# A change to a kernel

A Trainium2 kernel in raw Bass. Each change is traced through the code before it is run; then its result is given, and at the end why.

## The inputs

From the reference program:

~~~python
D_MODEL = 1024
BATCH = 1
SEQ = 512
DEPTH = 1
CHUNK = 64
Q_BLOCK = 128
N_MEM = 256
MIX_WIDTH = D_MODEL
FOX_WIDTH = MIX_WIDTH // 2
HGRN_WIDTH = MIX_WIDTH - FOX_WIDTH
FOX_HEAD_DIM = 64
FOX_HEADS = FOX_WIDTH // FOX_HEAD_DIM
HGRN_KEY_DIM = 128
HGRN_HEADS = HGRN_WIDTH // HGRN_KEY_DIM
HGRN_VAL_DIM = HGRN_WIDTH // HGRN_HEADS
X_HEADS = 4
X_HEAD_DIM = D_MODEL // X_HEADS
D_FF = 4 * D_MODEL
EPS = 1e-6
SPLITS = (FOX_WIDTH, FOX_WIDTH, FOX_WIDTH, FOX_HEADS, HGRN_WIDTH, HGRN_WIDTH, HGRN_WIDTH, HGRN_WIDTH)
IN_COLS = sum(SPLITS)
CONV_CH = D_MODEL
CONV_K = 31
D_INNER = 2 * D_MODEL
HEAD_DIM = 64
N_HEADS = D_INNER // HEAD_DIM
N_GROUPS = 8
HEADS_PER_GROUP = N_HEADS // N_GROUPS
D_STATE = 128
SSM_CONV_K = 4
XBC_CH = D_INNER + 2 * N_GROUPS * D_STATE
FFN_HIDDEN = ((8 * D_MODEL // 3 + 255) // 256) * 256
RMS_EPS = 1e-6
LN_EPS = 1e-5
OFF_Z = 2 * CONV_CH
OFF_XBC = OFF_Z + D_INNER
OFF_DT = OFF_XBC + XBC_CH
OFF_GATE = OFF_DT + N_HEADS
def setup_inputs(seed=0):
    out = dict(first_inputs(seed))
    for name, value in second_inputs(seed + 1).items():
        if name != "x":
            out[name + "_2"] = value
    return out
def setup_inputs(seed=0):
    import zlib
    import numpy as np
    out = dict(_drawn_inputs(seed))
    spreads = {}
    factors = {'hgrn_lb_logits': 7.492,
     'hgrn_norm_g': 4.696,
     'norm_x_g': 8.0,
     'norm_mem_g': 8.0,
     'gate_b_2': 8.0,
     'glu_b_2': 5.726,
     'conv_dw_b_2': 3.191,
     'conv_ln_b_2': 6.3,
     'conv_pw_b_2': 3.911,
     'ssm_conv_b_2': 2.914,
     'norm_ff_g': 8.0}
    for name, (base, spread) in spreads.items():
        noise = np.random.default_rng([zlib.crc32(name.encode()), seed]).standard_normal(out[name].shape)
        drawn = base * np.exp(spread * noise) if base else spread * noise
        out[name] = jnp.asarray(drawn.astype(out[name].dtype))
    for name, factor in factors.items():
        out[name] = (out[name] * factor).astype(out[name].dtype)
    return out
~~~

## The kernel

This version passes the check below. Parts that the changes do not touch are left out, as marked.

~~~python
from contextlib import ExitStack
import concourse.bass as bass
from concourse import mybir
import numpy as np
P = 128
S = 512
D = 1024
KT = D // P
TT = S // P
NMEM = 256
MT = NMEM // P
EPS = 1e-6
LN_EPS = 1e-5
NEG = -1.0e30
HG = 4
LEVELS = 8
FH = 8
FD = 64
XH = 4
XD = 256
FF1 = 4096
CONV_K = 31
SK = 4
GROUPS = 8
HPG = 4
NSH = GROUPS * HPG
# ... lines 27 to 29 left out
STRIP = KT * P
# ... lines 31 to 35 left out
ALU = mybir.AluOpType
ACT = mybir.ActivationFunctionType
AX_X = mybir.AxisListType.X
def stream():
    at, out = {}, []
    def add(name, items):
        at[name] = len(out)
        out.extend(items)
# ... lines 44 to 74 left out
def group_strips(g):
    return [("xs", 2 * g), ("xs", 2 * g + 1), ("bm", g), ("cm", g), ("z", 2 * g), ("z", 2 * g + 1)]
AT, STREAM = stream()
NS = len(STREAM)
NS_FULL = AT["down2"]
VEC = [("mix_g", 8), ("mem_g", 8), ("x_g", 8), ("ff_g", 8), ("final_g", 8), ("pre_g", 8), ("ffn_g", 8),
# ... lines 81 to 87 left out
NVEC = _n
CONST = [("ones", P), ("ident", P), ("tri", P), ("neg", P), ("lev", LEVELS * P), ("reset", S), ("eps", 2)]
# ... lines 90 to 93 left out
NCONST = _n
# ... lines 95 to 111 left out
ARENA = 15366
LAST_BLOCK = 2
def val(c, i, per):
    return c if i is None else i * per + c
FILL = {(t, l): 1 + 3 * t + n for t in range(HG) for n, l in enumerate((4, "hs", "ho"))}
def block_kernel(nc, xT, memT, weights, weights6, vectors, consts, scratch, spill, outT):
    with ExitStack() as ctx:
        def sb(name, shape, dt=F32):
            return ctx.enter_context(nc.sbuf_tensor(name, shape, dt))
        sems = {}
        def sem(name):
            if name not in sems:
                sems[name] = ctx.enter_context(nc.semaphore(name))
            return sems[name]
        h = sb("h", [P, KT * S])
        XA = (sb("XAh", [P, KT * S], F32R), sb("XAl", [P, KT * S], F32R))
        NRAW = 2
# ... lines 129 to 142 left out
        with nc.sbuf_tensor("XBh", [P, KT * S], F32R) as xbh, nc.sbuf_tensor("XBl", [P, KT * S], F32R) as xbl:
            XB = (xbh, xbl)
        early = sb("early", [P, 2 * KT * S])
        def carve(base, at, *shape):
            n = int(np.prod(shape))
            a = base[:, at[0]:at[0] + n]
            at[0] += n
            assert at[0] <= (ARENA if base is arena else 2 * KT * S), at[0]
            if len(shape) == 2:
                return a.rearrange("p (a b) -> p a b", a=shape[0])
            if len(shape) == 3:
                return a.rearrange("p (a b c) -> p a b c", a=shape[0], b=shape[1])
            return a
        bank = [ctx.enter_context(nc.psum_tensor(f"bank{s}", [P, S], F32)) for s in range(4)]
        work = [ctx.enter_context(nc.psum_tensor(f"work{s}", [P, S], F32)) for s in range(4)]
        def V(name, t=0, n=1):
            return vec[:, VOFF[name] + t:VOFF[name] + t + n]
        def C(name, t=0):
            return cst[:, COFF[name] + t * P:COFF[name] + (t + 1) * P]
        ones, ident, tri = C("ones"), C("ident"), C("tri")
        reset = cst[:, COFF["reset"]:COFF["reset"] + S]
        def tile(a, n, w=S):
            if isinstance(n, int):
                return a[:, n * S:n * S + w]
            return a[:, bass.ds(n * S, w)]
        def blocks(a):
            return a.rearrange("p (a b) -> p a b", b=P)
# ... lines 170 to 193 left out
        VW = S + CONV_K - 1
# ... lines 195 to 198 left out
        xdt, xde, btok = carve(arena, at, TT, 2 * P), carve(arena, at, 3, 2 * P), carve(arena, at, 3, P)
        zs2 = carve(arena, at, 2, 2, S)
        cbm, Ab, Mm = carve(arena, at, S), carve(arena, at, 2, S), carve(arena, at, 2, S)
        Ss, acs = carve(arena, at, 3, P), carve(arena, at, S)
# ... lines 203 to 207 left out
        dacs = carve(arena, at, 2, TT, NSH)
# ... lines 209 to 211 left out
        def cv(t):
            return vpad[:, t, 0:S]
# ... lines 214 to 216 left out
        s_dte, s_dl = small[:, 64:72], small[:, 72:80]
# ... lines 218 to 224 left out
        HI = {n: KT * k for k, n in enumerate(["in", "mem", "w_out", "xo", "pre", "conv", "mix", "ffn"])}
        XN, SQN, NORM = {}, {}, {}
# ... lines 227 to 237 left out
        def wait_full(eng, key):
            b, n = uses[key]
            eng.wait_ge(wk_done[b], n + 1)
            return work[b]
        def free(ins, key):
            ins.then_inc(wk_free[uses[key][0]], 1)
        def wait_read(eng, key):
            b, n = uses[key]
            eng.wait_ge(wk_free[b], n + 1)
        block = ctx.enter_context(nc.Block())
        @block.tensor
        def _(pe):
            mm, turn = nc.tensor.matmul, nc.tensor.transpose
            def strip(j, X, kts=range(KT), xn=None, i=None, per=4, w=S):
# ... lines 252 to 255 left out
                for n, k in enumerate(kts):
# ... lines 257 to 261 left out
                    last = mm(bank[s][:, 0:w], lo, tile(X[0], k, w), start=False, stop=(n == len(kts) - 1))
                last.then_inc(strip_done, 1)
            def tiles_from(name, n=KT):
                return [XN[name] + k for k in range(n)]
            def work_bank(key, b):
                uses[key] = (b, used[b])
                if used[b]:
                    pe.wait_ge(wk_free[b], used[b])
                used[b] += 1
                return work[b]
            def norm(k, b=3):
                w = work_bank(("norm", k), b)
                pe.wait_ge(ssum_rdy, k + 1)
                mm(w[:, :], ones, ssum[:, :], start=True, stop=True).then_inc(wk_done[b], 1)
            def turn_tile(key, b, src, n=TT):
                w = work_bank(key, b)
                for c in range(n):
                    last = turn(w[:, c * P:(c + 1) * P], src[:, c * P:(c + 1) * P], ident)
                last.then_inc(wk_done[b], 1)
            def turn_values(t):
                pe.wait_ge(sem("hg_raw"), 2 * HG + t + 1)
                turn_tile(("gi", t), t % 2, xt[:, t % 2, :])
# ... lines 284 to 292 left out
            def fox_strip(n):
                strip(AT["fox", n], XA)
                if 3 <= n <= 6:
                    pe.wait_ge(sem("fv_raw"), n - 2)
                    turn_tile(("fv", n - 3), 2, xt[:, (n - 3) % 2, :])
            for t in range(HG):
                for l in range(LEVELS):
# ... lines 300 to 311 left out
                    for c in range(TT):
                        last = mm(w[:, c * P:(c + 1) * P], a[:, c * P:(c + 1) * P], b[:, c * P:(c + 1) * P],
                                  start=True, stop=True)
                    last.then_inc(wk_done[l % 2], 1)
                pe.wait_ge(sem("h_qk"), t + 1)
                turn_tile(("kt", t), 2, hZ[:, 0, :], 3)
# ... lines 318 to 320 left out
                for c in range(3):
                    last = mm(w[:, c * P:(c + 1) * P], hkt[:, c, :], hgi[:, c, t * P:(t + 1) * P],
                              start=True, stop=True)
                last.then_inc(wk_done[3], 1)
                fox_strip(FILL[t, "ho"])
                w = work_bank(("ho", t), 2)
                pe.wait_ge(sem("h_s"), t + 1)
                for c in range(TT):
                    last = mm(w[:, c * P:(c + 1) * P], hgi[:, c, t * P:(t + 1) * P], hattn[:, c * P:(c + 1) * P],
                              start=True, stop=(c == 0))
                    if c:
                        last = mm(w[:, c * P:(c + 1) * P], hS[:, c - 1, :], hZ[:, 2, c * P:(c + 1) * P],
                                  start=False, stop=True)
                last.then_inc(wk_done[2], 1)
                w = work_bank(("hn", t), 3)
                wait_read(pe, ("ho", t))
                mm(w[:, :], ones, sq[:, t % 2, :], start=True, stop=True).then_inc(wk_done[3], 1)
            def nf(hd):
                w = work_bank(("nf", hd), 2)
                if hd == 0:
                    pe.wait_ge(sem("f_neg"), 1)
                mm(w[:, :], ident[0:FH, hd:hd + 1].broadcast_to([FH, P]), fneg[0:FH, :], start=True,
                   stop=True).then_inc(wk_done[2], 1)
            def fox_scores(u):
                hd, i = u // TT, u % TT
                w = work_bank(("fs", u), u % 2)
                po, ft = FD * (hd % 2), hd // 2
                mm(w[:, 0:(i + 1) * P], fq[po:po + FD, ft * S + i * P:ft * S + (i + 1) * P],
                   fk[po:po + FD, ft * S:ft * S + (i + 1) * P], start=True, stop=False)
                mm(w[:, i * P:(i + 1) * P], ident_bf[:, :], neg_bf[:, :], start=False, stop=True)\
                    .then_inc(wk_done[u % 2], 1)
            def fox_out(u):
                hd, i = u // TT, u % TT
                if u % 8 == 0:
                    work_bank(("fo", u // 8), 3)
                po = FD * (hd % 2)
                wait_read(pe, ("ft", u))
                for c in range(i + 1):
                    last = mm(work[3][po:po + FD, i * P:(i + 1) * P], fv[:, c, hd * FD:(hd + 1) * FD],
                              fPT[:, u % 2, c * P:(c + 1) * P], start=(c == 0), stop=(c == i))
                if u % 8 == 7:
                    last.then_inc(wk_done[3], 1)
            def mem_turn(t):
                pe.wait_ge(sem("mv_raw"), t + 1)
                turn_tile(("mv", t), 2, xt[:, t % 2, :], MT)
# ... lines 366 to 394 left out
            def x_scores(u):
                a, i = u // TT, u % TT
                w = work_bank(("xs", u), u % 2)
                if u == 0:
                    pe.wait_ge(sem("xq_rdy"), 1)
                for c in range(2):
                    k = 2 * a + c
                    last = mm(w[:, 0:NMEM], xqf[:, k * S + i * P:k * S + (i + 1) * P],
                              memk[:, k * NMEM:(k + 1) * NMEM], start=(c == 0), stop=(c == 1))
                last.then_inc(wk_done[u % 2], 1)
            def x_out(k):
                a = k // 2
                wait_read(pe, ("xt", TT * a + TT - 1))
                w = work_bank(("xo", k), 3)
                for c in range(MT):
                    last = mm(w[:, :], memv[:, c, k * P:(k + 1) * P], xPT[:, a % 2, c, :],
                              start=(c == 0), stop=(c == MT - 1))
                last.then_inc(wk_done[3], 1)
            x_scores(0)
            x_scores(1)
            for u in range(XH * TT):
# ... lines 416 to 418 left out
                turn_tile(("xt", u), 2, xP[:, u % 4, :], MT)
                if u % 2 and u > TT:
                    x_out((u - 5) // 2)
            x_out(KT - 2)
# ... lines 423 to 442 left out
            for n in range(2 * KT):
                strip(AT["glu"] + n, XA)
            w = work_bank("dacs", 2)
            pe.wait_ge(sem("s_acs"), 1)
            for c in range(TT):
                turn(w[:, c * NSH:(c + 1) * NSH], xt[0:NSH, 1, c * P:(c + 1) * P], ident[0:NSH, 0:NSH])
                last = turn(w[:, (TT + c) * NSH:(TT + c + 1) * NSH], acs[0:NSH, c * P:(c + 1) * P],
                            ident[0:NSH, 0:NSH])
            last.then_inc(wk_done[2], 1)
            def group_turns(g):
                x = xfs[g % 2]
                for q in range(2):
                    pe.wait_ge(sem("g_xf"), 4 * g + q + 1)
                    turn_tile(("x", g, q), q, x[q])
                pe.wait_ge(sem("g_xf"), 4 * g + 4)
                turn_tile(("b", g), 2, x[2], 3)
                w = work_bank(("cb", g), 3)
                for c in range(TT):
                    last = mm(w[:, c * P:(c + 1) * P], x[2][:, c * P:(c + 1) * P], x[3][:, c * P:(c + 1) * P],
                              start=True, stop=True)
                last.then_inc(wk_done[3], 1)
            def pair_states(g, q):
                w = work_bank(("st", g, q), 0)
                wait_read(pe, ("b", g))
                pe.wait_ge(sem("g_xde"), 2 * g + q + 1)
                for c in range(3):
                    last = mm(w[:, c * P:(c + 1) * P], btok[:, c, :], xde[:, c, q * P:(q + 1) * P],
                              start=True, stop=True)
                last.then_inc(wk_done[0], 1)
            def pair_out(g, q):
                w = work_bank(("y", g, q), 1)
                pe.wait_ge(sem("g_cp"), 2 * g + q + 1)
                pe.wait_ge(sem("g_ab"), 2 * g + q + 1)
                for hh in range(2):
                    o = w[hh * 64:(hh + 1) * 64, :]
                    for c in range(TT):
                        last = mm(o[:, c * P:(c + 1) * P], xdt[:, c, q * P + hh * 64:q * P + (hh + 1) * 64],
                                  Mm[:, hh, c * P:(c + 1) * P], start=True, stop=(c == 0))
                        if c:
                            last = mm(o[:, c * P:(c + 1) * P], Ss[:, c - 1, hh * 64:(hh + 1) * 64],
                                      Ab[:, hh, c * P:(c + 1) * P], start=False, stop=True)
                last.then_inc(wk_done[1], 1)
            def group_norm(g):
                w = work_bank(("gn", g), 3)
                pe.wait_ge(sem("g_sq"), g + 1)
                mm(w[:, :], ones, sq[:, 0, :], start=True, stop=False)
                mm(w[:, :], ones, sq[:, 1, :], start=False, stop=True).then_inc(wk_done[3], 1)
            for g in range(-1, GROUPS):
                for k in range(6):
                    if g + 1 < GROUPS:
                        strip(AT["ssd", g + 1, k], XA)
                        for t in OUT0_AT.get(k, []) if g == 4 else []:
                            strip(AT["out0", t], XB, xn=tiles_from("y0") if t == 0 else None)
                    else:
                        strip(AT["gssm"] + k, XA)
                    if g < 0:
                        continue
                    if k == 0:
                        group_turns(g)
                    elif k == 1:
                        pair_states(g, 0)
                        if g:
# ... lines 505 to 511 left out
            strip(AT["gssm"] + 6, XA)
            group_norm(GROUPS - 1)
            strip(AT["gssm"] + 7, XA)
            for n in range(KT):
# ... lines 516 to 541 left out
        def _(sp):
# ... lines 543 to 554 left out
                        .then_inc(raw_ready[u], 16)
            for j in range(2 * turns + 2, NS):
                sp.wait_ge(w_lo, j - 1)
                w = weights[j] if j < NS_FULL else weights6[j - NS_FULL]
                sp.dma_start(raw[j % 2][:, 0:w.shape[1]], w).then_inc(raw_ready[j % 2], 16)
            for n in range(0, KT, 2):
                sp.wait_ge(sem("result"), n + 2)
                sp.dma_start(outT[:, n * S:(n + 2) * S], tile(h, n, 2 * S)).then_inc(sem("stored"), 16)
            sp.wait_ge(sem("stored"), 16 * KT // 2)
        @block.gpsimd
        def _(pool):
            def low(s, r, j, i):
                pool.wait_ge(w_hi, val(j + 1, i, 4))
                nc.gpsimd.tensor_tensor(wl[s][:, :], raw[r][:, :], wh[s][:, :].bitcast(F32), ALU.subtract)\
                    .then_inc(w_lo, 1)
            first = (AT["ssd", 0, 0] + 4) // 4 * 4
            with pool.Fori(0, first // 4) as i:
                for u in range(4):
                    low(u, u % 2, u, i)
            if LAST_BLOCK == 1:
                return
            def decays(g, q):
                n, hd = 2 * g + q, 4 * g + 2 * q
                a4 = Ab.rearrange("p h (c l) -> p h c l", c=TT)
                acol = dacs[:, 1, :, hd:hd + 2].rearrange("p c (h o) -> p h c o", o=1)
                pool.wait_ge(sem("spread"), 16 * (n + 1))
                if n == 0:
                    wait_read(pool, "dacs")
                sub = nc.gpsimd.tensor_tensor
                sub(s_dte.rearrange("p (h c o) -> p h c o", h=2, o=1), a4[:, :, :, P - 1:P], acol, ALU.subtract)
                pool.drain().then_inc(sem("g_dte"), 1)
                sub(Mm.rearrange("p h (c l) -> p h c l", c=TT), a4, acol.broadcast_to([P, 2, TT, P]), ALU.subtract)
                pool.drain()
                nc.gpsimd.tensor_scalar(Mm[:, :, :], Mm[:, :, :], 0.0, None, ALU.min)
                pool.drain().then_inc(sem("g_seg"), 1)
            def decayed_c(g, q):
                pool.wait_ge(sem("g_exp"), 3 * (2 * g + q) + 3)
                pool.wait_ge(sem("g_xf"), 4 * g + 4)
                c = xfs[g % 2][3].rearrange("p (a b) -> p a b", a=1)
                nc.gpsimd.tensor_tensor(Ab[:, :, :], Ab[:, :, :], c.broadcast_to([P, 2, S]), ALU.mult)
                pool.drain().then_inc(sem("g_ab"), 1)
            j = first
            for g in range(-1, GROUPS):
                for k in range(6):
                    at_slot = AT["ssd", g + 1, k] if g + 1 < GROUPS else AT["gssm"] + k
                    at_slot += len(OUT0_AT.get(k, [])) if g == 4 else 0
                    if k in (1, 4) and g >= 0:
                        decayed_c(g, k // 3)
                    while j <= at_slot + 4:
                        low(j % 4, j % 2, j, None)
                        j += 1
                    if k == 5 and g + 1 < GROUPS:
                        decays(g + 1, 0)
                    if k == 2 and g >= 0:
                        decays(g, 1)
            def lows(j, end):
                while j % 4:
                    low(j % 4, j % 2, j, None)
                    j += 1
                with pool.Fori(0, (end - j) // 4) as i:
                    for u in range(4):
                        pool.wait_ge(w_hi, i * 4 + (j + u + 1))
                        nc.gpsimd.tensor_tensor(wl[u][:, :], raw[u % 2][:, :], wh[u][:, :].bitcast(F32), ALU.subtract)\
                            .then_inc(w_lo, 1)
                for n in range(j + (end - j) // 4 * 4, end):
                    low(n % 4, n % 2, n, None)
            lows(j, AT["gu0"] + 4)
            for n in range(KT):
                pool.wait_ge(sem("post_x"), n + 1)
                nc.gpsimd.tensor_tensor(tile(h, n), tile(h, n), xt[:, n % 2, :], ALU.add)
                pool.drain().then_inc(h_upd, 1)
            lows(AT["gu0"] + 4, NS)
        @block.scalar
        def _(act):
            act_ = nc.scalar.activation
            def high(j, i=None, per=4):
                act.wait_ge(raw_ready[j % 2], val(16 * (j // 2 + 1), i, 8 * per))
                act_(wh[j % 4][:, :], raw[j % 2][:, :], ACT.Copy).then_inc(w_hi, 1)
            def step(j, i=None, per=4, last=False):
                if j + 4 < NS and not last:
                    act.wait_ge(strip_done, val(j + 1, i, per))
                    high(j + 4, i, per)
            def square(src, t, k, w=S):
                act.wait_ge(h_upd, k + 1)
                act_(sq[:, t % 2, 0:w], src, ACT.Square).then_inc(sq_done, 1)
            def high_tile(src, g, t, k, w=S):
                act.wait_ge(h_upd, k + 1)
                act_(tile(XA[0], t, w), src, ACT.Identity, scale=g).then_inc(hi_done, 1)
                act_(sq[:, t % 2, 0:w], src, ACT.Square).then_inc(sq_done, 1)
            def root(k, b=3, scale=1.0 / D, eps=EPS, dst=std, w=S):
                ps = wait_full(act, ("norm", k))
                free(act_(dst[:, 0:w], ps[:, 0:w], ACT.Sqrt, bias=eps_ap(eps), scale=scale), ("norm", k))
            def eps_ap(e):
                return cst[:, COFF["eps"] + (0 if e == EPS else 1):COFF["eps"] + (0 if e == EPS else 1) + 1]
# ... lines 649 to 661 left out
            def turned_values(t):
                ps = wait_full(act, ("gi", t))
                free(act_(hgi[:, :, t * P:(t + 1) * P], blocks(ps[:, :]), ACT.Copy), ("gi", t))
# ... lines 665 to 681 left out
            def out_root(t):
                ps = wait_full(act, ("hn", t))
                free(act_(std[:, :], ps[:, :], ACT.Sqrt, bias=eps_ap(EPS), scale=1.0 / P), ("hn", t))
            def fox_step(n):
                step(AT["fox", n])
                if 3 <= n <= 6:
                    ps = wait_full(act, ("fv", n - 3))
                    free(act_(fv[:, :, (n - 3) * P:(n - 2) * P], blocks(ps[:, :]), ACT.Copy), ("fv", n - 3))
            def level_exps(t, l):
                half = 1 << (l - 1)
                e = hE[:, l % 2, :].rearrange("p (n c) -> p n c", c=2 * half)
                act.wait_ge(sem("h_d"), 7 * t + l)
                act_(e[:, :, 0:half], e[:, :, 0:half], ACT.Exp, scale=-1.0)
                act_(e[:, :, half:], e[:, :, half:], ACT.Exp).then_inc(sem("h_e"), 1)
            for t in range(HG):
                if t == 0:
                    level_exps(t, 1)
                for l in range(1, LEVELS):
# ... lines 700 to 703 left out
                    if (t, l) in FILL:
                        fox_step(FILL[t, l])
                        act.wait_ge(sem("gg_raw"), t + 1)
                        act_(tile(hgg, t), tile(hgg, t), ACT.Silu).then_inc(sem("gg_s"), 1)
                    if l == 3 and t:
                        out_root(t - 1)
                    if t == 2 and l == 5:
                        act.wait_ge(sem("f_abs"), 1)
                        act_(xt[0:FH, 0, :], xt[0:FH, 0, :], ACT.Exp, scale=-1.0).then_inc(sem("f_exp"), 1)
                    if t == 2 and l == 7:
                        act.wait_ge(sem("f_one"), 1)
                        act_(xt[0:FH, 1, :], xt[0:FH, 1, :], ACT.Ln).then_inc(sem("f_exp"), 1)
# ... lines 716 to 730 left out
            for t in range(KT):
                high_tile(mem_in[:, t * NMEM:(t + 1) * NMEM], V("mem_g", t), t, SQN["mem"] + t, NMEM)
            def nf(hd):
                ps = wait_full(act, ("nf", hd))
                free(act_(nfb[:, hd % 2, :], ps[:, :], ACT.Copy), ("nf", hd))
            def fox_exp(u):
                n = (u % TT + 1) * P
                act.wait_ge(sem("f_s"), u + 1)
                act_(fS[:, u % 4, 0:n], fS[:, u % 4, 0:n], ACT.Exp, bias=s_nm[:, u % 4:u % 4 + 1], scale=-1.0,
                     accum_out=s_rs[:, u % 4:u % 4 + 1]).then_inc(sem("f_e"), 1)
            def mem_turned(t):
                ps = wait_full(act, ("mv", t))
                free(act_(memv[:, :, t * P:(t + 1) * P], blocks(ps[:, 0:NMEM]), ACT.Copy), ("mv", t))
# ... lines 744 to 746 left out
            for u in range(FH * TT):
                if u + 1 < FH * TT:
                    fox_exp(u + 1)
                if u % 2 == 0:
                    n = u // 2
                    step(AT["mem"] + n)
                    if n > KT:
                        mem_turned(n - KT - 1)
                if (u + 2) % TT == 0 and u + 2 < FH * TT:
                    nf((u + 2) // TT)
                n = (u % TT + 1) * P
# ... lines 758 to 767 left out
            def x_exp(u):
                act.wait_ge(sem("x_m"), u + 1)
                ps = wait_full(act, ("xs", u))
                free(act_(xP[:, u % 4, :], ps[:, 0:NMEM], ACT.Exp, bias=s_nm[:, u % 4:u % 4 + 1],
                          accum_out=s_rs[:, u % 4:u % 4 + 1]), ("xs", u))
# ... lines 773 to 807 left out
            for n in range(2 * KT):
                j, t = AT["glu"] + n, n // 2
                step(j)
                if n % 2:
# ... lines 812 to 815 left out
                    act.drain().then_inc(bank_free[j % 4], 1)
            ps = wait_full(act, "dacs")
            free(act_(dacs.rearrange("p a b c -> p (a b c)"), ps[:, 0:2 * TT * NSH], ACT.Copy), "dacs")
            def spread(n):
                if n:
                    act.wait_ge(wk_done[1], uses[("y", (n - 1) // 2, (n - 1) % 2)][1] + 1)
                act.dma_start(Ab[:, :, :], scratch[2 * n:2 * n + 2, :].partition_broadcast(P))\
                    .then_inc(sem("spread"), 16)
            def leave(ins, j):
                ins.then_inc(bank_free[j % 4], 1)
# ... lines 826 to 850 left out
            def x_of_group(g):
                return XN["y0" if g < 4 else "y1"] + 2 * (g % 4)
            def exps(g, q):
                n = 2 * g + q
                act.wait_ge(sem("g_dte"), n + 1)
                act_(s_dte, s_dte, ACT.Exp).then_inc(sem("g_exp"), 1)
                act.wait_ge(sem("g_seg"), n + 1)
                act_(Mm[:, :, :], Mm[:, :, :], ACT.Exp).then_inc(sem("g_exp"), 1)
                a4 = Ab.rearrange("p h (c l) -> p h c l", c=TT)
                act_(s_dl.rearrange("p (h c o) -> p h c o", h=2, o=1), a4[:, :, :, P - 1:P], ACT.Exp)
                act.drain()
                act_(Ab[:, :, :], Ab[:, :, :], ACT.Exp)
                act.drain().then_inc(sem("g_exp"), 1)
            def y_square(g, q):
                act.wait_ge(sem("g_y"), 2 * g + q + 1)
                ins = act_(sq[:, q, :], zs2[:, g % 2, q, :], ACT.Square)
                if q:
                    ins.then_inc(sem("g_sq"), 1)
            def group_root(g):
                ps = wait_full(act, ("gn", g))
                free(act_(std[:, :], ps[:, :], ACT.Sqrt, bias=eps_ap(EPS), scale=1.0 / (2 * P)), ("gn", g))
            def gate(name, col, t, after=None):
                j = AT[name] + t
                step(j)
                act.wait_ge(strip_done, j + 1)
                if after:
                    act.wait_ge(*after)
                leave(act_(gates[t], bank[j % 4][:, :], ACT.Sigmoid, bias=V("gate_b", col + t)), j)
# ... lines 879 to 975 left out
        def _(dve):
            TTop, STT, TS = nc.vector.tensor_tensor, nc.vector.scalar_tensor_tensor, nc.vector.tensor_scalar
            copy = nc.vector.tensor_copy
            def taken(j, i=None, per=4):
                dve.wait_ge(strip_done, val(j + 1, i, per))
                return bank[j % 4]
            def leave(ins, j):
                ins.then_inc(bank_free[j % 4], 1)
            def split(src, X, k, w=S):
                copy(tile(X[0], k, w), src)
                dve.drain()
                TTop(tile(X[1], k, w), src, tile(X[0], k, w).bitcast(F32), ALU.subtract).then_inc(x_ready, 1)
            def sum_square(t, k, w=S):
                dve.wait_ge(sq_done, k + 1)
                if t == 0:
                    copy(ssum[:, 0:w], sq[:, 0, 0:w])
                else:
                    TTop(ssum[:, 0:w], ssum[:, 0:w], sq[:, t % 2, 0:w], ALU.add)
                dve.drain()
            def low_tile(src, g, t, name, w=S):
                dve.wait_ge(hi_done, HI[name] + t + 1)
                STT(tile(XA[1], t, w), src, g, tile(XA[0], t, w).bitcast(F32), ALU.mult, ALU.subtract)\
                    .then_inc(x_ready, 1)
                sum_square(t, SQN[name] + t, w)
            def prep(src, g, name, w=S):
                for t in range(KT):
                    dve.drain().then_inc(h_upd, 1)
                    if t:
                        low_tile(src(t - 1), V(g, t - 1), t - 1, name, w)
                low_tile(src(KT - 1), V(g, KT - 1), KT - 1, name, w)
            def invert(k, dst, w=S):
                dve.drain().then_inc(ssum_rdy, 1)
                wait_read(dve, ("norm", k))
                nc.vector.reciprocal(dst[:, 0:w], std[:, 0:w])
                dve.drain()
            def residual(n, name, j, g=None):
                ps = taken(j)
                leave(TTop(tile(h, n), tile(h, n), ps[:, :], ALU.add), j)
                dve.drain().then_inc(h_upd, 1)
                for t in ([n - 1] if n else []) + ([n] if n == KT - 1 else []):
                    if g is None:
                        sum_square(t, SQN[name] + t)
                    else:
                        low_tile(tile(h, t), V(g, t), t, name)
# ... lines 1020 to 1073 left out
            def out_rstd(t):
                wait_read(dve, ("hn", t))
                nc.vector.reciprocal(std[:, :], std[:, :])
                dve.drain()
            def out_norm(t):
                dve.wait_ge(sem("gg_s"), t + 1)
                TTop(tile(hb, t), tile(hb, t), std[:, :], ALU.mult)
                dve.drain()
                STT(tile(hb, t), tile(hb, t), V("hgrn_g"), tile(hgg, t), ALU.mult, ALU.mult)
                dve.drain()
            def distance(t, l):
                half = 1 << (l - 1)
                b = tile(hb, t).rearrange("p (n c) -> p n c", c=2 * half)
                TTop(hE[:, l % 2, :].rearrange("p (n c) -> p n c", c=2 * half), b,
                     b[:, :, half - 1:half].broadcast_to([P, S // (2 * half), 2 * half]), ALU.subtract)\
                    .then_inc(sem("h_d"), 1)
            def gather(t, l):
                ps = wait_full(dve, ("level", t, l))
                mask = C("lev", l).rearrange("p (a b) -> p a b", a=1).broadcast_to([P, TT, P])
                if l == 0:
                    if t:
                        dve.wait_ge(wk_done[2], uses[("ho", t - 1)][1] + 1)
                    free(TTop(blocks(hattn), blocks(ps[:, :]), mask, ALU.mult), ("level", t, l))
                else:
                    free(nc.vector.copy_predicated(blocks(hattn), mask.bitcast(I32), blocks(ps[:, :])),
                         ("level", t, l))
                dve.drain()
            def one_plus(rows, exp_done, one):
                dve.wait_ge(exp_done, 1)
                TS(xt[0:rows, 1, :], xt[0:rows, 0, :], 1.0, None, ALU.add)
                dve.drain()
                TS(ssum[0:rows, :], xt[0:rows, 1, :], -1.0, None, ALU.add)
                dve.drain()
                TTop(xt[0:rows, 0, :], xt[0:rows, 0, :], ssum[0:rows, :], ALU.subtract)
                dve.drain().then_inc(one, 1)
            def log_one_plus(rows, exp_done):
                dve.wait_ge(exp_done, 2)
                TTop(xt[0:rows, 1, :], xt[0:rows, 1, :], xt[0:rows, 0, :], ALU.add)
                dve.drain()
# ... lines 1113 to 1140 left out
                    def halves(a, k):
                        return a.rearrange("p (n c) -> p n c", c=2 * half)[:, :, k * half:(k + 1) * half]
# ... lines 1143 to 1183 left out
            def fox_logits(u):
                hd, n = u // TT, (u % TT + 1) * P
                if u % TT == 0:
                    wait_read(dve, ("nf", hd))
                ps = wait_full(dve, ("fs", u))
                if u >= 4:
                    dve.wait_ge(wk_done[2], uses[("ft", u - 4)][1] + 1)
                free(nc.vector.tensor_tensor_reduce(
                    out=fS[:, u % 4, 0:n], in0=ps[:, 0:n], in1=nfb[:, hd % 2, 0:n], scale=-1.0, scalar=3.0e38,
                    op0=ALU.add, op1=ALU.min, accum_out=s_nm[:, u % 4:u % 4 + 1]), ("fs", u))
                dve.drain().then_inc(sem("f_s"), 1)
            def mem_in_strip(n):
                j = AT["mem"] + n
                ps = taken(j)
                if n < KT:
                    leave(TTop(memk[:, n * NMEM:(n + 1) * NMEM], ps[:, 0:NMEM], memrstd, ALU.mult), j)
                else:
                    t = n - KT
                    if t >= 2:
                        dve.wait_ge(wk_done[2], uses[("mv", t - 2)][1] + 1)
                    leave(TTop(xt[:, t % 2, 0:NMEM], ps[:, 0:NMEM], memrstd, ALU.mult), j)
                    dve.drain().then_inc(sem("mv_raw"), 1)
            def normalise(sums_ready, n, a, u, done):
                dve.wait_ge(sums_ready, u + 1) if sums_ready is not None else None
                nc.vector.reciprocal(s_ri[:, u % 4:u % 4 + 1], s_rs[:, u % 4:u % 4 + 1])
                dve.drain()
                TS(a[:, u % 4, 0:n], a[:, u % 4, 0:n], s_ri[:, u % 4:u % 4 + 1], None, ALU.mult)
                dve.drain().then_inc(done, 1)
            def split_work(key, k):
                ps = wait_full(dve, key)
                copy(tile(XB[0], k), ps[:, :])
                dve.drain()
                free(TTop(tile(XB[1], k), ps[:, :], tile(XB[0], k).bitcast(F32), ALU.subtract), key)
                dve.drain().then_inc(x_ready, 1)
# ... lines 1218 to 1245 left out
            def x_max(u):
                ps = wait_full(dve, ("xs", u))
                nc.vector.tensor_reduce(s_nm[:, u % 4:u % 4 + 1], ps[:, 0:NMEM], AX_X, ALU.max, negate=True)\
                    .then_inc(sem("x_m"), 1)
            x_max(0)
            x_max(1)
            for u in range(XH * TT):
                wait_read(dve, ("xs", u))
                normalise(None, NMEM, xP, u, sem("x_p"))
                if u % 2 and u > 5:
                    split_work(("xo", (u - 7) // 2), (u - 7) // 2)
                if u + 2 < XH * TT:
# ... lines 1258 to 1265 left out
            def hidden(j, u, i):
                ps = taken(j, i, 16)
                leave(STT(xt[:, u % 2, :], ps[:, :], 0.0, rstd[:, :], ALU.max, ALU.mult), j)
                dve.drain()
                TTop(xt[:, u % 2, :], xt[:, u % 2, :], xt[:, u % 2, :], ALU.mult)
                dve.drain()
                split(xt[:, u % 2, :], XB, u)
# ... lines 1273 to 1285 left out
            def scale_tile(n, g):
                STT(tile(h, n), tile(h, n), g, rstd[:, :], ALU.mult, ALU.mult)
# ... lines 1288 to 1301 left out
            def pre_low(t):
                dve.wait_ge(hi_done, HI["pre"] + t + 1)
                TTop(tile(XA[1], t), xt[:, t % 2, :], tile(XA[0], t).bitcast(F32), ALU.subtract).then_inc(x_ready, 1)
            for t in range(KT):
                STT(xt[:, t % 2, :], tile(h, t), V("pre_g", t), rstd[:, :], ALU.mult, ALU.mult)
# ... lines 1307 to 1312 left out
            ps = taken(AT["dt"])
            leave(TS(acs[0:NSH, :], ps[0:NSH, :], V("dt_b")[0:NSH, :], None, ALU.add), AT["dt"])
            dve.drain()
            STT(xt[0:NSH, 0, :], acs[0:NSH, :], -1.0, acs[0:NSH, :], ALU.mult, ALU.max)
# ... lines 1317 to 1320 left out
            dve.drain()
            TS(acs[0:NSH, :], xt[0:NSH, 1, :], s_nea[0:NSH, :], -1.0, ALU.mult, ALU.mult)
            dve.drain()
            nc.vector.tensor_tensor_scan(acs[0:NSH, :], reset[0:NSH, :], acs[0:NSH, :], 0.0, ALU.mult, ALU.add)
            dve.drain().then_inc(sem("s_acs"), 1)
            def depthwise(part):
                t, first = part // 4, CONV_K - 1 - part % 4 * 8
                v, c = vpad[:, t, :], ssum[:, :]
                if part % 4 == 0:
                    TS(c, v[:, CONV_K - 1:], V("dw_w", t * CONV_K + CONV_K - 1), V("dw_b", t), ALU.mult, ALU.add)
                for k in range(min(first, CONV_K - 2), max(first - 8, -1), -1):
                    dve.drain()
                    STT(v[:, 0:S] if k == 0 else c, v[:, k:k + S], V("dw_w", t * CONV_K + k), c, ALU.mult, ALU.add)
                dve.drain()
            parts = iter(range(4 * KT))
            glu_parts = [0, 2, 1, 2, 1, 2, 1, 1]
            dw_slots = {(g, k): 1 for g in range(GROUPS) for k in (3, 5)}
            dw_slots |= {(4, 2): 1, (4, 3): 2, (4, 4): 1, (4, 5): 4}
            assert sum(glu_parts) + sum(dw_slots.values()) == 4 * KT
# ... lines 1340 to 1348 left out
            def convolve(g, k):
                ct = [2 * g, 2 * g + 1, 16 + g, 24 + g][k]
                x = xt[:, k % 2, :]
                dve.wait_ge(sem("g_tap"), 4 * g + k + 1)
                for tap in range(1, SK):
                    STT(x, rawp[:, k % 2, tap:tap + S], V("sc_w", ct * SK + tap), x, ALU.mult, ALU.add)
                    if tap < SK - 1:
                        dve.drain()
                dve.drain().then_inc(sem("g_raw"), 1)
            def heads(a):
                return a.rearrange("p c (h v) -> p c h v", h=2)
            def group_tokens(g):
                for q in range(2):
                    ps = wait_full(dve, ("x", g, q))
                    dt = dacs[:, 0, :, 4 * g + 2 * q:4 * g + 2 * q + 2].rearrange("p c (h o) -> p c h o", o=1)
                    if g == 0:
                        wait_read(dve, "dacs")
                    free(TTop(heads(xdt[:, :, q * P:(q + 1) * P]), ps[:, :].rearrange("p (c h v) -> p c h v", c=TT, h=2),
                              dt.broadcast_to([P, TT, 2, 64]), ALU.mult), ("x", g, q))
                ps = wait_full(dve, ("cb", g))
                free(TTop(blocks(cbm), blocks(ps[:, :]),
                          tri.rearrange("p (a b) -> p a b", a=1).broadcast_to([P, TT, P]), ALU.mult), ("cb", g))
                dve.drain()
            def to_end(g, q):
                dve.wait_ge(sem("g_exp"), 3 * (2 * g + q) + 1)
                TTop(heads(xde[:, :, q * P:(q + 1) * P]), heads(xdt[:, 0:3, q * P:(q + 1) * P]),
                     s_dte.rearrange("p (h c o) -> p c h o", h=2, o=1)[:, 0:3].broadcast_to([P, 3, 2, 64]), ALU.mult)
                dve.drain().then_inc(sem("g_xde"), 1)
            def products(g, q):
                n = 2 * g + q
                dve.wait_ge(sem("g_exp"), 3 * n + 2)
                TTop(Mm[:, :, :], Mm[:, :, :], cbm.rearrange("p (a b) -> p a b", a=1).broadcast_to([P, 2, S]), ALU.mult)
                ps = wait_full(dve, ("st", g, q))
                dve.wait_ge(sem("g_exp"), 3 * n + 3)
                copy(Ss[:, 0, :], ps[:, 0:P])
                for c in (1, 2):
                    dve.drain()
                    dl = s_dl.rearrange("p (h c) -> p h c", h=2)[:, :, c:c + 1].broadcast_to([P, 2, 64])
                    TTop(Ss[:, c, :].rearrange("p (h v) -> p h v", h=2),
                         Ss[:, c - 1, :].rearrange("p (h v) -> p h v", h=2), dl, ALU.mult)
                    dve.drain()
                    ins = TTop(Ss[:, c, :], Ss[:, c, :], ps[:, c * P:(c + 1) * P], ALU.add)
                free(ins, ("st", g, q))
                dve.drain().then_inc(sem("g_cp"), 1)
            def pair_out(g, q):
                ps = wait_full(dve, ("y", g, q))
                y = ssm_y[:, :]
                free(STT(y, xfs[g % 2][q], V("dskip", 2 * g + q), ps[:, :], ALU.mult, ALU.add), ("y", g, q))
                dve.wait_ge(sem("g_z"), 2 * g + q + 1)
                dve.drain()
                z = zs2[:, g % 2, q, :]
                TTop(z, y, z, ALU.mult)
                dve.drain().then_inc(sem("g_y"), 1)
            def group_out(g):
                wait_read(dve, ("gn", g))
                nc.vector.reciprocal(std[:, :], std[:, :])
                dve.drain()
                for q in range(2):
                    z = zs2[:, g % 2, q, :]
                    STT(z, z, V("ssm_g", 2 * g + q), std[:, :], ALU.mult, ALU.mult)
                dve.drain()
                if g == 4:
                    dve.wait_ge(strip_done, AT["out0", KT - 1] + 1)
                for q in range(2):
                    copy(tile(XB[0], 2 * (g % 4) + q), zs2[:, g % 2, q, :])
                dve.drain()
                for q in range(2):
                    k = 2 * (g % 4) + q
                    TTop(tile(XB[1], k), zs2[:, g % 2, q, :], tile(XB[0], k).bitcast(F32), ALU.subtract)\
                        .then_inc(x_ready, 1)
            ssm_y = std
            for g in range(-1, GROUPS):
                for k in range(6):
                    if g >= 0:
                        if k == 0:
                            if g:
                                pair_out(g - 1, 1)
                            group_tokens(g)
                            to_end(g, 0)
                        elif k == 1:
                            products(g, 0)
                        elif k == 2:
                            if g:
                                group_out(g - 1)
                            to_end(g, 1)
                        elif k == 3:
                            pair_out(g, 0)
                        elif k == 4:
                            products(g, 1)
                        for _ in range(dw_slots.get((g, k), 0)):
                            depthwise(next(parts))
                    if g + 1 < GROUPS and (k < 3 or k == 4):
                        convolve(g + 1, min(k, 3))
            pair_out(GROUPS - 1, 1)
            group_out(GROUPS - 1)
            copy(ssum[:, :], cv(0))
            for n in range(1, KT):
                dve.drain()
                TTop(ssum[:, :], ssum[:, :], cv(n), ALU.add)
            dve.drain().then_inc(ssum_rdy, 1)
            dve.wait_ge(sem("gates_s"), 1)
            dve.wait_ge(sem("acc_in"), 16)
            def out1(n):
                j = AT["ssmout1"] + n
                ps = taken(j)
                leave(TTop(tile(acc, n), tile(acc, n), ps[:, :], ALU.add), j)
                dve.drain()
                TTop(tile(acc, n), tile(acc, n), gates[n], ALU.mult)
                dve.drain().then_inc(sem("acc_g"), 1)
            for n in range(3):
                out1(n)
            wait_read(dve, ("norm", NORM["conv"]))
            for n in range(KT):
                TTop(cv(n), cv(n), mu, ALU.subtract)
                dve.drain().then_inc(h_upd, 1)
                if n:
# ... lines 1465 to 1478 left out
            for n in range(KT):
                dve.wait_ge(hi_done, HI["conv"] + n + 1)
                TTop(tile(XB[1], n), cv(n), tile(XB[0], n).bitcast(F32), ALU.subtract).then_inc(x_ready, 1)
            dve.wait_ge(sem("gates_s"), 2)
            def mix_low(n):
                dve.wait_ge(hi_done, HI["mix"] + n + 1)
                TTop(tile(XA[1], n), tile(acc, n), tile(XA[0], n).bitcast(F32), ALU.subtract).then_inc(x_ready, 1)
            for n in range(KT):
                j = AT["pw"] + n
# ... lines 1488 to 1546 left out
def by_features(a):
    t, f = a.shape
    return np.ascontiguousarray(a.T.reshape(f // P, P, t).transpose(1, 0, 2).reshape(P, -1))
def strip_of(w, n, k0=0, kn=KT):
    part = w[k0 * P:(k0 + kn) * P, n * P:(n + 1) * P]
    if part.shape[1] < P:
        part = np.pad(part, ((0, 0), (0, P - part.shape[1])))
    return part.reshape(kn, P, P).transpose(1, 0, 2).reshape(P, kn * P)
def columns(v):
    v = np.asarray(v).reshape(-1)
    n = -(-v.size // P)
    return np.pad(v, (0, n * P - v.size)).reshape(n, P).T
# ... lines 1559 to 1585 left out
def kernel(**inputs):
# ... lines 1587 to 1590 left out
    for name, a in lay_out(inputs).items():
        arrays[f"in_{name}"] = a
        args.append(nc.dram_tensor(f"in_{name}", a.shape, mybir.dt.from_np(a.dtype), kind="ExternalInput").ap())
    args.append(nc.dram_tensor("scratch", (NSH, S), F32, kind="Internal").ap())
    args.append(nc.dram_tensor("spill", (P, KT, S), F32, kind="Internal").ap())
    args.append(nc.dram_tensor("out_0", (P, KT * S), F32, kind="ExternalOutput").ap())
# ... lines 1597 to 1601 left out
~~~

## The check

Each version is built for the chip and then run in the instruction-level simulator with its race detector on. The run must end, and the outputs must be finite and agree with the reference within bounds. A version can fail by a data race, a semaphore race, a deadlock, NaN or inf, wrong values, a read of memory that it has not written, or a refusal by the build. The simulator fills memory that was never written with NaN and refuses most reads of bytes that still belong to an earlier tile. The race detector takes semaphore waits and drains, with what follows from them, as order. Queue order serves between TensorE's matmuls and transposes, except in the row-tile case below; on another engine it does not order a compute instruction's write after an earlier compute instruction's read, whatever the distance. It also counts as data races, when nothing orders them, two engines on one PSUM bank and 32-partition quadrant, reads included; two matmuls from different row tiles of one tiling mode into one bank and quadrant; and two Pool instructions in which different Q7 cores both read or both write the same 16 partitions, the cores being counted from each operand's start partition. A wait on an engine's compute instruction covers its earlier compute instructions. Most reads of SBUF or PSUM bytes last written under another tensor's name are refused, padding included.

## Change 1, to the kernel above

~~~diff
--- before.py
+++ after.py
@@ -473,14 +473,15 @@
                 w = work_bank(("y", g, q), 1)
                 pe.wait_ge(sem("g_cp"), 2 * g + q + 1)
                 pe.wait_ge(sem("g_ab"), 2 * g + q + 1)
-                for hh in range(2):
-                    o = w[hh * 64:(hh + 1) * 64, :]
-                    for c in range(TT):
-                        last = mm(o[:, c * P:(c + 1) * P], xdt[:, c, q * P + hh * 64:q * P + (hh + 1) * 64],
+                for c in range(TT):
+                    for hh in range(2):
+                        last = mm(w[hh * 64:(hh + 1) * 64, c * P:(c + 1) * P],
+                                  xdt[:, c, q * P + hh * 64:q * P + (hh + 1) * 64],
                                   Mm[:, hh, c * P:(c + 1) * P], start=True, stop=(c == 0))
-                        if c:
-                            last = mm(o[:, c * P:(c + 1) * P], Ss[:, c - 1, hh * 64:(hh + 1) * 64],
-                                      Ab[:, hh, c * P:(c + 1) * P], start=False, stop=True)
+                    for hh in range(2 if c else 0):
+                        last = mm(w[hh * 64:(hh + 1) * 64, c * P:(c + 1) * P],
+                                  Ss[:, c - 1, hh * 64:(hh + 1) * 64],
+                                  Ab[:, hh, c * P:(c + 1) * P], start=False, stop=True)
                 last.then_inc(wk_done[1], 1)
             def group_norm(g):
                 w = work_bank(("gn", g), 3)
@@ -573,20 +574,6 @@
                     low(u, u % 2, u, i)
             if LAST_BLOCK == 1:
                 return
-            def decays(g, q):
-                n, hd = 2 * g + q, 4 * g + 2 * q
-                a4 = Ab.rearrange("p h (c l) -> p h c l", c=TT)
-                acol = dacs[:, 1, :, hd:hd + 2].rearrange("p c (h o) -> p h c o", o=1)
-                pool.wait_ge(sem("spread"), 16 * (n + 1))
-                if n == 0:
-                    wait_read(pool, "dacs")
-                sub = nc.gpsimd.tensor_tensor
-                sub(s_dte.rearrange("p (h c o) -> p h c o", h=2, o=1), a4[:, :, :, P - 1:P], acol, ALU.subtract)
-                pool.drain().then_inc(sem("g_dte"), 1)
-                sub(Mm.rearrange("p h (c l) -> p h c l", c=TT), a4, acol.broadcast_to([P, 2, TT, P]), ALU.subtract)
-                pool.drain()
-                nc.gpsimd.tensor_scalar(Mm[:, :, :], Mm[:, :, :], 0.0, None, ALU.min)
-                pool.drain().then_inc(sem("g_seg"), 1)
             def decayed_c(g, q):
                 pool.wait_ge(sem("g_exp"), 3 * (2 * g + q) + 3)
                 pool.wait_ge(sem("g_xf"), 4 * g + 4)
@@ -603,10 +590,6 @@
                     while j <= at_slot + 4:
                         low(j % 4, j % 2, j, None)
                         j += 1
-                    if k == 5 and g + 1 < GROUPS:
-                        decays(g + 1, 0)
-                    if k == 2 and g >= 0:
-                        decays(g, 1)
             def lows(j, end):
                 while j % 4:
                     low(j % 4, j % 2, j, None)
@@ -1369,6 +1352,20 @@
                 free(TTop(blocks(cbm), blocks(ps[:, :]),
                           tri.rearrange("p (a b) -> p a b", a=1).broadcast_to([P, TT, P]), ALU.mult), ("cb", g))
                 dve.drain()
+            def decays(g, q):
+                n, hd = 2 * g + q, 4 * g + 2 * q
+                a4 = Ab.rearrange("p h (c l) -> p h c l", c=TT)
+                acol = dacs[:, 1, :, hd:hd + 2].rearrange("p c (h o) -> p h c o", o=1)
+                dve.wait_ge(sem("spread"), 16 * (n + 1))
+                if n == 0:
+                    wait_read(dve, "dacs")
+                TTop(s_dte.rearrange("p (h c o) -> p h c o", h=2, o=1), a4[:, :, :, P - 1:P], acol, ALU.subtract)
+                dve.drain().then_inc(sem("g_dte"), 1)
+                for hh in range(2):
+                    for c in range(TT):
+                        TS(Mm[:, hh, c * P:(c + 1) * P], Ab[:, hh, c * P:(c + 1) * P],
+                           dacs[:, 1, c, hd + hh:hd + hh + 1], 0.0, ALU.subtract, ALU.min)
+                dve.drain().then_inc(sem("g_seg"), 1)
             def to_end(g, q):
                 dve.wait_ge(sem("g_exp"), 3 * (2 * g + q) + 1)
                 TTop(heads(xde[:, :, q * P:(q + 1) * P]), heads(xdt[:, 0:3, q * P:(q + 1) * P]),
@@ -1439,6 +1436,10 @@
                             depthwise(next(parts))
                     if g + 1 < GROUPS and (k < 3 or k == 4):
                         convolve(g + 1, min(k, 3))
+                    if k == 2 and g >= 0:
+                        decays(g, 1)
+                    if k == 5 and g + 1 < GROUPS:
+                        decays(g + 1, 0)
             pair_out(GROUPS - 1, 1)
             group_out(GROUPS - 1)
             copy(ssum[:, :], cv(0))
~~~

### Trace

1. Hunks in order.
 - PE `pair_out`: the loops become c outer, hh inner. For each c, both `start=True` matmuls come first, then both `start=False` ones. It touches work bank 1, `xdt`, `Mm`, `Ss`, `Ab` and `wk_done[1]`.
 - Pool: `decays` is removed. It waited on `spread` and `dacs`, wrote `s_dte` and `Mm`, and incremented `g_dte` and `g_seg`.
 - Pool slot loop: the calls `decays(g + 1, 0)` at k=5 and `decays(g, 1)` at k=2 are removed.
 - DVE: `decays` is added. It makes one `TTop` into `s_dte`, then eight `TS` from `Ab` to `Mm` (subtract, then min), with the same two increments.
 - DVE slot loop: `decays(g, 1)` is called at the end of k=2 and `decays(g + 1, 0)` at the end of k=5, both after `convolve`.

2. PE order: does a `start=True` now clear bits that a later accumulation needs?
 - Each output is `w[hh*64:(hh+1)*64, c*P:(c+1)*P]`, so hh=0 writes quadrants 0 and 1 and hh=1 writes quadrants 2 and 3.
 - The Trainium skill's page on PSUM says a first matmul clears the whole 2 KiB bank, but only over the quadrants it writes.
 - c=0: two starting matmuls and no accumulation, since `range(2 if c else 0)` is empty.
 - c=1: the hh=0 start clears quadrants 0 and 1 and sets columns 128..255. The hh=1 start clears quadrants 2 and 3 and sets the same columns there. The hh=0 accumulation then finds its bits set, and hh=1 likewise.
 - c=3 repeats this on columns 384..511. Columns of earlier c lose their bits, but nothing accumulates there again and the data stay.
 - The values are right.

3. PE tiles: could two matmuls into the bank come from different row tiles? `xdt[:, c, ...]`, `Mm[:, hh, ...]`, `Ss[:, c - 1, ...]` and `Ab[:, hh, ...]` all span 128 partitions, so the row group is the full array in every one. Only the column tile differs. `last` is the c=3, hh=1 accumulation, the final one issued, and it carries the increment of `wk_done[1]`. Matmuls complete in program order, so the count still covers all of them.

4. Operands of the DVE `decays`. `TS` takes a [128,128] slice of `Ab`, a [128,1] pointer scalar `dacs[:, 1, c, hd + hh:hd + hh + 1]`, and the immediate 0.0. All are in SBUF from partition 0.
 - The result is min(Ab − acol, 0), as the old two Pool instructions gave.
 - For n=15, hd = 4·7+2 = 30, so the last column is 31 of NSH=32, in bounds.
 - `TTop` into `s_dte` keeps its old shapes.

5. Data order for the first call, `decays(0, 0)` at g=−1, k=5.
 - `dve.wait_ge(sem("spread"), 16)` covers the DMA into `Ab`. `wait_read(dve, "dacs")` covers the ACT copy into `dacs`.
 - ACT reads `s_dte` after `act.wait_ge(sem("g_dte"), n + 1)`, and `Mm` after its wait on `g_seg`. Both increments sit on drains that follow the writes.
 - ACT overwrites `Ab` only after `g_seg`, which comes after the eight reads.
 - The first call holds, and leaves `g_dte`=1 and `g_seg`=1.

6. Reuse of `Mm` and `s_dte` by a later call n. The wait on `spread` to 16(n+1) rests on ACT's `spread(n)`, which waits `wk_done[1]` for the previous `y`. So the PE reads of `Mm` and `Ab` are over. The previous `to_end`, the reader of `s_dte`, is an earlier DVE instruction followed by `dve.drain()`. No race appears here.

7. Where does each DVE consumer of the decays stand relative to the new calls? The first trips are run with semaphore values.
 - g=−1, k=5: `decays(0, 0)` raises `g_dte` to 1 and `g_seg` to 1. ACT's `exps(0, 0)` can then run its three increments, so `g_exp` reaches 3.
 - g=0, k=0: `group_tokens(0)`, then `to_end(0, 0)`, which waits `g_exp` ≥ 3·0+1 = 1. Met.
 - g=0, k=1: `products(0, 0)` waits `g_exp` ≥ 2 and ≥ 3. Met, and `g_cp` becomes 1.
 - g=0, k=2: `if g:` skips `group_out`. Then `to_end(g, 1)` is `to_end(0, 1)`, whose first line is `dve.wait_ge(sem("g_exp"), 3 * (2 * g + q) + 1)`, that is `g_exp` ≥ 4.

8. Who can raise `g_exp` to 4? In the printed code its increments are the three in `exps`. The fourth is the first one of `exps(0, 1)`, which stands after `act.wait_ge(sem("g_dte"), n + 1)` with n=1, so `g_dte` ≥ 2.
 - `g_dte` is raised only by the line in `decays`. The second raise is `decays(0, 1)`.
 - That call now stands on the DVE in the same trip g=0, k=2, but after the `if g >= 0:` body that holds `to_end(g, 1)`, and after `convolve(g + 1, 2)`.
 - So DVE waits for `g_exp` = 4, ACT waits for `g_dte` = 2, and the instruction that gives `g_dte` = 2 lies behind DVE's own wait.

9. Could some other path break the cycle? Before the change Pool ran `decays(0, 1)` on its own queue while DVE sat in `to_end`, so the wait could be met. The hunk that deletes Pool's `if k == 2 and g >= 0: decays(g, 1)` takes that producer away. DVE's queue is strict FIFO on the Trainium skill's TensorE page, and the wait is on that queue, so it cannot pass over it. The call sites of `exps` are left out, but any placement leaves its own printed `g_dte` wait in force.

10. The k=5 call: `decays(1, 0)` would precede `to_end(1, 0)` at g=1, k=0, so that half is placed properly. Only the q=1 half is late, and it fails at the first group, before any later group is reached.

11. Ranking. The PE reorder and the operands hold, and no unordered access was found up to the stall. The circular wait among `to_end(0, 1)`, `exps(0, 1)` and `decays(0, 1)` does not depend on timing. The forecast is that the run stops at group 0, slot 2, with DVE waiting for `g_exp` ≥ 4 and ACT for `g_dte` ≥ 2.

Verdict before the run: it deadlocks (chance of passing: 2 in 100).

### Result

The version deadlocked.

~~~text
DeadlockException: Deadlock detected!
simulate(): machine quiescent with 22 timeline(s) still parked — deadlock:
  Core 0: ACT waits for DVE, DVE waits for ACT.
  The program has branches, so an instruction said to be still to come may never run.
  Core 0: ACT is stuck at I-10082 (Activation, kernel.py:839): g_dte (Sem176) is 1 and must be >= 2. DVE I-13234 (Drain, just before kernel.py:1366) would add 1, but comes 9 instructions after I-13223, where DVE is stuck; 14 more instructions would add to it.
  Core 0: DVE is stuck at I-13223 (TensorTensor, kernel.
~~~

## Trying a fix

Steps 7 to 9 found this. DVE I-13223, a TensorTensor, is `to_end(0, 1)`; ACT's `g_dte` 1 against 2 is `exps(0, 1)`; the late Drain is in `decays(0, 1)`. The DVE part is cut. The repair must put `decays(g, 1)` directly before `to_end(g, 1)`.

~~~diff
--- before.py
+++ after.py
@@ -1428,4 +1428,5 @@
                             if g:
                                 group_out(g - 1)
+                            decays(g, 1)
                             to_end(g, 1)
                         elif k == 3:
@@ -1437,6 +1438,4 @@
                     if g + 1 < GROUPS and (k < 3 or k == 4):
                         convolve(g + 1, min(k, 3))
-                    if k == 2 and g >= 0:
-                        decays(g, 1)
                     if k == 5 and g + 1 < GROUPS:
                         decays(g + 1, 0)
~~~

`to_end(g, 1)` already needed the results of `decays(g, 1)`, so its `spread` wait adds no new dependency there, and `g_dte` reaches 2 before the wait for `g_exp` 4. The `s_dte` and `Mm` reuse stays ordered. The remaining risk is `decays(g + 1, 0)` at k=5: left-out ACT code could issue that `spread` only after a wait for the later `pair_out(g, 1)`. The matching Pool slot makes this unlikely. Chance of passing: 84 in 100.

The patched version passed the check.

The run confirms that `decays(g, 1)` ahead of `to_end(g, 1)` ends the circular wait; the patched version was not run on a chip. The forecast's "must put `decays(g, 1)` directly before" is stricter than the fault asks: the call has to stand before that wait on the DVE's queue. This cures the fault and keeps the whole change: `to_end(g, 1)` already needed what `decays(g, 1)` waits for, so the `spread` wait, new on the DVE's queue, adds no dependency in that slot. The k=5 risk in the forecast was a guess at left-out ACT lines, and no hang showed there.

## Why change 1 failed

The rule is that an in-order queue cannot pass its own wait, so whatever the wait needs from that same queue, directly or through another engine, has to be issued before it. It comes from the Trainium skill's TensorE page, which calls the DVE strict FIFO. Before the change Pool's own queue ran `decays(g, 1)` while DVE waited. By the code's waits a chip would hang as well; the Trainium skill's page on debugging hangs lists unsatisfiable semaphore waits as a cause (not run).

The trace in hindsight. The forecast before the first run was right. Steps 7 and 8 decided it, and both hold. The message's 14 further increments agree with them: 1 + 1 + 14 = 16 calls of `decays`.

Step 9 allowed for the left-out call sites of `exps`; the printed wait inside `exps` sufficed. The patched version differs from the failing one only in the place of `decays(g, 1)`. Its pass settles for the simulator the doubts about the PE reorder in steps 2 and 3, the operands in step 4, the reuse in step 6 and the k=5 call in step 10.

To carry over. When work moves from one engine's queue to another's, check that it is issued on the new queue before any wait there that depends on it, directly or through a third engine; run the semaphore counts for each call site of the loop, since here only one of the two was late.
